# A change to a kernel

A Trainium2 kernel in Tile. Each change is traced through the code before it is run; then its result is given, and at the end why.

## The reference

~~~python
import jax, jax.numpy as jnp
from jax import lax
import numpy as np
D_MODEL = 1024
BATCH = 1
SEQ = 2048
DEPTH = 1
N_MIXERS = 2
MLSTM_HEADS = 4
MLSTM_DK = 128
MLSTM_DV = D_MODEL // MLSTM_HEADS
MLSTM_CHUNK = 128
QK_WIDTH = MLSTM_HEADS * MLSTM_DK
V_WIDTH = MLSTM_HEADS * MLSTM_DV
N_GATE_COLS = 4 * MLSTM_HEADS
MLSTM_IN_WIDTH = 2 * QK_WIDTH + 2 * V_WIDTH + N_GATE_COLS
FORGET_BIAS = 3.0
POOL_WINDOWS = (2, 4, 8, 16)
POOL_GROUPS = len(POOL_WINDOWS)
POOL_GROUP_WIDTH = D_MODEL // POOL_GROUPS
D_FF = 4 * D_MODEL
PLE_DIM = 256
N_MLSTM_LAYERS = (DEPTH + N_MIXERS - 1) // N_MIXERS
N_POOL_LAYERS = DEPTH // N_MIXERS
EPS = 1e-6
kernel_name = 'hybrid_mlstm_pool_encoder'
def rmsnorm(x, gain):
    x32 = x.astype(jnp.float32)
    y = x32 * lax.rsqrt(jnp.mean(jnp.square(x32), axis=-1, keepdims=True) + EPS)
    return (y * gain.astype(jnp.float32)).astype(x.dtype)
def mlstm_scan(q, k, v, i_pre, f_pre):
    B, H, S, DK = q.shape
    DV = v.shape[-1]
    L = MLSTM_CHUNK
    NC = S // L
    def chunks(t):
        return jnp.moveaxis(t.reshape((B, H, NC, L) + t.shape[3:]), 2, 0)
    qc, kc, vc = chunks(q), chunks(k), chunks(v)
    ic = chunks(i_pre)
    bc = jnp.cumsum(chunks(jax.nn.log_sigmoid(f_pre)), axis=-1)
    lower = jnp.tril(jnp.ones((L, L), dtype=bool))
    def step(carry, xs):
        C, n, m = carry
        q_, k_, v_, i_, b_ = xs
        b_last = b_[..., -1]
        log_d = jnp.where(lower, b_[..., :, None] - b_[..., None, :] + i_[..., None, :], -jnp.inf)
        log_inter = b_ + m[..., None]
        m_t = jnp.maximum(log_inter, jnp.max(log_d, axis=-1))
        d = jnp.exp(log_d - m_t[..., None])
        inter = jnp.exp(log_inter - m_t)
        s = jnp.einsum('bhtd,bhsd->bhts', q_, k_) * d
        num = jnp.einsum('bhts,bhsv->bhtv', s, v_) + inter[..., None] * jnp.einsum('bhtd,bhvd->bhtv', q_, C)
        den = jnp.sum(s, axis=-1) + inter * jnp.einsum('bhtd,bhd->bht', q_, n)
        h = num / jnp.maximum(jnp.abs(den), jnp.exp(-m_t))[..., None]
        log_w = b_last[..., None] - b_ + i_
        m_new = jnp.maximum(b_last + m, jnp.max(log_w, axis=-1))
        w = jnp.exp(log_w - m_new[..., None])
        decay = jnp.exp(b_last + m - m_new)
        C = decay[..., None, None] * C + jnp.einsum('bhsv,bhsd->bhvd', w[..., None] * v_, k_)
        n = decay[..., None] * n + jnp.einsum('bhs,bhsd->bhd', w, k_)
        return (C, n, m_new), h
    init = (jnp.zeros((B, H, DV, DK), jnp.float32),
            jnp.zeros((B, H, DK), jnp.float32),
            jnp.zeros((B, H), jnp.float32))
    _, hs = lax.scan(step, init, (qc, kc, vc, ic, bc))
    return jnp.moveaxis(hs, 0, 2).reshape(B, H, S, DV)
def mlstm_mixer(xn, w_in, b_gates, head_norm, w_out):
    B, S, _ = xn.shape
    u = xn @ w_in
    q, k, v, o, g = jnp.split(u, [QK_WIDTH, 2 * QK_WIDTH, 2 * QK_WIDTH + V_WIDTH,
                                  2 * QK_WIDTH + 2 * V_WIDTH], axis=-1)
    q = q.reshape(B, S, MLSTM_HEADS, MLSTM_DK).transpose(0, 2, 1, 3).astype(jnp.float32)
    k = (k.reshape(B, S, MLSTM_HEADS, MLSTM_DK).transpose(0, 2, 1, 3).astype(jnp.float32)
         * (MLSTM_DK ** -0.5))
    v = v.reshape(B, S, MLSTM_HEADS, MLSTM_DV).transpose(0, 2, 1, 3).astype(jnp.float32)
    g = g.reshape(B, S, 4, MLSTM_HEADS).astype(jnp.float32) + b_gates.astype(jnp.float32)
    g = g.transpose(2, 0, 3, 1)
    h_fwd = mlstm_scan(q, k, v, g[0], g[1])
    flip = lambda t: jnp.flip(t, axis=2)
    h_bwd = flip(mlstm_scan(flip(q), flip(k), flip(v), flip(g[2]), flip(g[3])))
    h = (h_fwd + h_bwd).transpose(0, 2, 1, 3)
    h = h * lax.rsqrt(jnp.mean(jnp.square(h), axis=-1, keepdims=True) + EPS)
    h = h * head_norm.astype(jnp.float32).reshape(MLSTM_HEADS, MLSTM_DV)
    h = h.reshape(B, S, V_WIDTH) * jax.nn.sigmoid(o.astype(jnp.float32))
    return h.astype(xn.dtype) @ w_out
def pool_mixer(xn, w_in, w_grp, scale, w_out):
    B, S, D = xn.shape
    u = (xn @ w_in).astype(jnp.float32)
    cs = jnp.concatenate([jnp.zeros((B, 1, D), jnp.float32), jnp.cumsum(u, axis=1)], axis=1)
    t = jnp.arange(S)
    pooled = []
    for gi, win in enumerate(POOL_WINDOWS):
        c0, c1 = gi * POOL_GROUP_WIDTH, (gi + 1) * POOL_GROUP_WIDTH
        lo = jnp.clip(t - win // 2, 0, S)
        hi = jnp.clip(t + win - win // 2, 0, S)
        csg = cs[:, :, c0:c1]
        mean = (csg[:, hi] - csg[:, lo]) / (hi - lo).astype(jnp.float32)[None, :, None]
        pooled.append(mean)
    y = jnp.concatenate(pooled, axis=-1) - u
    y = jnp.einsum('bsgc,gcd->bsgd', y.reshape(B, S, POOL_GROUPS, POOL_GROUP_WIDTH),
                   w_grp.astype(jnp.float32)).reshape(B, S, D)
    y = y * scale.astype(jnp.float32)
    return y.astype(xn.dtype) @ w_out
def sqrelu_mlp(xn, w1, w2):
    return jnp.square(jax.nn.relu(xn @ w1)) @ w2
def setup_inputs(seed: int = 0) -> dict:
    key = jax.random.key(seed)
    ks = jax.random.split(key, 24)
    def nrm(k, shape, fan_in):
        return jax.random.normal(k, shape, jnp.float32) * (fan_in ** -0.5)
    def gain(k, shape):
        return 1.0 + 0.05 * jax.random.normal(k, shape, jnp.float32)
    nA, nB = N_MLSTM_LAYERS, N_POOL_LAYERS
    gate_base = jnp.array([0.0, FORGET_BIAS, 0.0, FORGET_BIAS], jnp.float32)[None, :, None]
    return {
        'x': jax.random.normal(ks[0], (BATCH, SEQ, D_MODEL), jnp.float32),
        'p': jax.random.normal(ks[1], (DEPTH, BATCH, SEQ, PLE_DIM), jnp.float32),
        'norm_mix': gain(ks[2], (DEPTH, D_MODEL)),
        'norm_mlp': gain(ks[3], (DEPTH, D_MODEL)),
        'norm_ple': gain(ks[4], (DEPTH, D_MODEL)),
        'norm_final': gain(ks[5], (D_MODEL,)),
        'mlstm_w_in': nrm(ks[6], (nA, D_MODEL, MLSTM_IN_WIDTH), D_MODEL),
        'mlstm_b_gates': gate_base + 0.1 * jax.random.normal(ks[7], (nA, 4, MLSTM_HEADS), jnp.float32),
        'mlstm_head_norm': gain(ks[8], (nA, V_WIDTH)),
        'mlstm_w_out': nrm(ks[9], (nA, V_WIDTH, D_MODEL), V_WIDTH),
        'pool_w_in': nrm(ks[10], (nB, D_MODEL, D_MODEL), D_MODEL),
        'pool_w_grp': nrm(ks[11], (nB, POOL_GROUPS, POOL_GROUP_WIDTH, POOL_GROUP_WIDTH), POOL_GROUP_WIDTH),
        'pool_scale': gain(ks[12], (nB, D_MODEL)),
        'pool_w_out': nrm(ks[13], (nB, D_MODEL, D_MODEL), D_MODEL),
        'mlp_w1': nrm(ks[14], (DEPTH, D_MODEL, D_FF), D_MODEL),
        'mlp_w2': nrm(ks[15], (DEPTH, D_FF, D_MODEL), D_FF),
        'ple_w': nrm(ks[16], (DEPTH, PLE_DIM, D_MODEL), PLE_DIM),
        'ple_gate_w': nrm(ks[17], (DEPTH, D_MODEL, D_MODEL), D_MODEL),
        'ple_gate_b': 0.02 * jax.random.normal(ks[18], (DEPTH, D_MODEL), jnp.float32),
    }
def reference(x, p, norm_mix, norm_mlp, norm_ple, norm_final,
              mlstm_w_in, mlstm_b_gates, mlstm_head_norm, mlstm_w_out,
              pool_w_in, pool_w_grp, pool_scale, pool_w_out,
              mlp_w1, mlp_w2, ple_w, ple_gate_w, ple_gate_b):
    h = x
    for i in range(DEPTH):
        xn = rmsnorm(h, norm_mix[i])
        j = i // N_MIXERS
        if i % N_MIXERS == 0:
            mix = mlstm_mixer(xn, mlstm_w_in[j], mlstm_b_gates[j], mlstm_head_norm[j], mlstm_w_out[j])
        else:
            mix = pool_mixer(xn, pool_w_in[j], pool_w_grp[j], pool_scale[j], pool_w_out[j])
        h = h + mix
        h = h + sqrelu_mlp(rmsnorm(h, norm_mlp[i]), mlp_w1[i], mlp_w2[i])
        gate = jax.nn.sigmoid((rmsnorm(h, norm_ple[i]) @ ple_gate_w[i] + ple_gate_b[i]).astype(jnp.float32))
        h = h + (gate * (p[i] @ ple_w[i]).astype(jnp.float32)).astype(h.dtype)
    return rmsnorm(h, norm_final)
_drawn_inputs = setup_inputs
def setup_inputs(seed=0):
    import zlib
    import numpy as np
    out = dict(_drawn_inputs(seed))
    spreads = {}
    factors = {'norm_ple': 23.113, 'ple_gate_b': 57.812}
    for name, (base, spread) in spreads.items():
        noise = np.random.default_rng([zlib.crc32(name.encode()), seed]).standard_normal(out[name].shape)
        drawn = base * np.exp(spread * noise) if base else spread * noise
        out[name] = __import__('jax').numpy.asarray(drawn.astype(out[name].dtype))
    for name, factor in factors.items():
        out[name] = (out[name] * factor).astype(out[name].dtype)
    return out
~~~

## The kernel

This version passes the check below. Parts that the changes do not touch are left out, as marked.

~~~python
from contextlib import ExitStack
import concourse.bass as bass
import concourse.tile as tile
from concourse import mybir
from concourse.masks import make_identity
from concourse._compat import with_exitstack
F32 = mybir.dt.float32
F32R = mybir.dt.float32r
AF = mybir.ActivationFunctionType
ALU = mybir.AluOpType
AX = mybir.AxisListType
PSUM = bass.MemoryType.PSUM
DRAM = bass.MemoryType.DRAM
P = 128
S = 2048
D = 1024
KD = D // P
NC = S // P
H = 4
DK = 128
DV = 256
DVE = DV + 1
DVX = DV + 2
DFF = 4096
# ... lines 25 to 28 left out
QC, KC, VC, OC, GC = 0, 512, 1024, 2048, 3072
# ... lines 30 to 49 left out
):
    nc = tc.nc
    x, p, out = x[0], p[0, 0], out[0]
    w_in, w_out, w1, w2, ple_w, gate_w = (w[0] for w in (w_in, w_out, w1, w2, ple_w, gate_w))
    const = ctx.enter_context(tc.tile_pool(name="const", bufs=1))
    dram = ctx.enter_context(tc.tile_pool(name="dram", bufs=1, space=DRAM))
    psm = ctx.enter_context(tc.tile_pool(name="psm", bufs=1, space=PSUM))
    sb = ctx.enter_context(tc.tile_pool(name="sb", bufs=1))
    def ps_mm(name):
        return psm.tile([P, 512], F32, tag="mm", bufs=4, name=name)
    def ps_tr(name):
# ... lines 61 to 63 left out
    def Ht(name, shape, dt=F32):
        return sb.tile(shape, dt, tag="H", bufs=NH, name=name)
    def Ot(name, shape, dt=F32):
        return sb.tile(shape, dt, tag="O", bufs=NO, name=name)
    def St(name, shape, dt=F32):
        return sb.tile(shape, dt, tag="S", bufs=6, name=name)
    class Engine:
        def __init__(self, engine):
            self.engine, self.last, self.strict = engine, None, False
# ... lines 73 to 86 left out
    V, A, G, TE, SP = Engine(nc.vector), Engine(nc.scalar), nc.gpsimd, Engine(nc.tensor), nc.sync
# ... lines 88 to 95 left out
    def act(o_, i_, func, **kw):
        name = "sigmoid" if func == AF.Sigmoid else "exp_ln"
        if name == "exp_ln" and table["set"] != name:
            in_order(lambda: A.preload_act_table_set("natural_log_exp_and_others"))
        table["set"] = name
        in_order(lambda: A.activation(o_, i_, func, **kw))
# ... lines 102 to 107 left out
    gains = {nm: const.tile([P, KD], F32, name=f"g_{nm}") for nm in ("mix", "hn")}
    def gain_load(nm, g):
        SP.dma_start(gains[nm], g.rearrange("(k p) -> p k", p=P))
    kq_d = dram.tile([NC, P, 2, H, P], F32, name="kq_d")
    kt_d = dram.tile([NC * P, 4, P], F32, name="kt_d")
    g_d = dram.tile([NC, 16, P], F32, name="g_d")
    v_d = dram.tile([NC, P, D], F32, name="v_d")
    og_d = dram.tile([NC, P, KD, P], F32, name="og_d")
# ... lines 116 to 120 left out
    def weave(main, side):
        n, done = len(main), 0
        for i, f in enumerate(main):
            upto = -(-(i + 1) * len(side) // n)
            for g in side[done:upto]:
                g()
            done = upto
            f()
    def split(hi, lo, src, eng=None):
        A.copy(hi, src)
        (eng or V).tensor_tensor(lo, src, hi.bitcast(F32), op=ALU.subtract)
    def rstd(ss, n):
        T = lambda nm: sb.tile([P, 8], F32, tag=nm, bufs=3, name=nm)[:, :n]
# ... lines 134 to 136 left out
        act(y, y, AF.Exp, scale=-0.5)
        V.tensor_tensor(t, a, y, op=ALU.mult)
        V.tensor_tensor(t, t, y, op=ALU.mult)
        V.tensor_scalar(t, t, -0.5, 1.5, op0=ALU.mult, op1=ALU.add)
        V.tensor_tensor(y, y, t, op=ALU.mult)
        return y
    def small(nm, bufs=3):
        return sb.tile([P, 8], F32, tag=nm, bufs=bufs, name=nm)
    def mm3(ps, lh, ll, rh, rl, first, last, **kw):
        TE.matmul(ps, lh, rh, start=first, stop=False, **kw)
        TE.matmul(ps, lh, rl, start=False, stop=False, **kw)
        TE.matmul(ps, ll, rh, start=False, stop=last, **kw)
    class Weight:
# ... lines 150 to 157 stand in the diff
                SP.dma_start(self.st[..., at:at + n], src)
                at += n
        def prep(self, eng=None):
            self.hi = Ht("whi", self.shape, F32R)
            self.lo = Ht("wlo", self.shape, F32R)
            split(self.hi, self.lo, self.st, eng)
            self.st = None
    def cols_w(w, c0, n=P):
        return Weight(w[:, c0:c0 + n].rearrange("(k p) n -> p k n", p=P), [P, KD, n])
    def rows_w(w, r0):
        return Weight(w[r0:r0 + P, :], [P, D])
    class Job:
        def __init__(self, groups, weights=(), side=()):
            self.groups, self.weights, self.side = groups, list(weights), list(side)
            self.ready = False
            self.at = [[] for _ in self.groups]
    def run(jobs):
        def dma(i):
            if i < len(jobs):
                for w in jobs[i].weights:
                    w.dma()
        for i, j in enumerate(jobs):
# ... lines 180 to 187 left out
            nxt = [w.prep for w in jobs[i + 1].weights] if i + 1 < len(jobs) else []
# ... lines 189 to 194 left out
    class Prep:
        order = staticmethod(lambda z: z.rearrange("p (j t) -> p j t", j=4))
        rows = staticmethod(lambda d, t: d[t])
        def __init__(self, load, gain, raws=None):
            self.load, self.gain = load, gain
            self.raw = raws
            self.hi, self.lo, self.pair = [None] * KD, [None] * KD, []
        def dma(self):
            if self.raw is None:
                self.raw = []
                for j in range(4):
                    t = Ot("raw", [P, D])
                    SP.dma_start(t, self.load(j))
                    self.raw.append(t)
# ... lines 209 to 218 left out
        def scale(self):
# ... lines 220 to 243 left out
        def tr1(self, j):
            pts = []
            if self.hi[0] is None:
                for k in range(0, KD, 2):
                    hl = [Ht("xT", [P, 2, 512], F32R) for _ in range(2)]
# ... lines 249 to 258 left out
            for i in range(2):
                for g4 in range(2):
                    hi, lo = self.pair[g4 * 2 + i]
                    A.copy(hi[:, :, sl], pts[g4][:, i * 256:(i + 1) * 256].rearrange("p (k t) -> p k t", t=P))
                for g4 in range(2):
                    hi, lo = self.pair[g4 * 2 + i]
# ... lines 265 to 268 left out
    def shuffle(dst, m, srcs, tile_=Ht):
# ... lines 270 to 275 left out
    def shuffled(src, m, tile_=Ht):
        z = tile_("z", [P, 2, 512])
        SP.dma_start(z, src[8 * m:8 * m + 8].rearrange("(k b) i q e -> (b i) k (q e)", b=4))
        return z
# ... lines 280 to 284 left out
    class Early(Prep):
        order = staticmethod(by_tile)
        rows = staticmethod(lambda d, t: by_quad(d, t))
        def __init__(self, load, gain, name):
            super().__init__(load, gain)
            self.d = dram.tile([32, 32, 4, P], F32, name=name)
            self.z = [None] * 4
        def norm(self):
            ss = small("sse4")
            junk = Ht("junk", [P, D])
            for j in range(4):
                A.activation(junk, self.raw[j], AF.Square, scale=1.0 / 32.0, accum_out=ss[:, j:j + 1])
            r = rstd(ss[:, :4], 4)
            for j in range(4):
                V.tensor_scalar_mul(self.raw[j], self.raw[j], r[:, j:j + 1])
        def put(self, m):
            shuffle(self.d, m, [t[:, m * 256:(m + 1) * 256] for t in self.raw])
# ... lines 302 to 308 stand in the diff
            z = self.z[k // 2][:, k % 2]
            A.activation(t[:, 0], z, AF.Copy, scale=g)
            V.scalar_tensor_tensor(t[:, 1], z, g, t[:, 0].bitcast(F32), op0=ALU.mult, op1=ALU.subtract)
            self.hi[k], self.lo[k] = t[:, 0], t[:, 1]
        def early(self):
            return [self.dma, self.norm] + [lambda m=m: self.put(m) for m in range(4)]
        def gets(self):
            return [lambda m=m: self.get(m) for m in range(4)]
        def trs(self):
            return [lambda k=k: self.tr(k) for k in range(KD)]
    gcol = const.tile([P, P], F32, name="gcol")
# ... lines 320 to 325 stand in the diff
            ps = bank("psf")
            for k in range(KD):
                mm3(ps, w.hi[:, k], w.lo[:, k], pr.hi[k], pr.lo[k], k == 0, k == KD - 1)
            evac(pr.order(ps), c0)
        return f
    def as_(like, t):
        return t.rearrange("p c (q t) -> p c q t", q=4) if len(like.shape) == 4 else t
    kty = {}
    def store(c, dst, src):
        (SP if c >= 8 else G).dma_start(dst, src)
    def k_shuffle(t, h, c0):
# ... lines 337 to 347 left out
        def f(ps, c0):
            t = St("ev", [P, 4, P])
            tv = as_(ps, t)
            if qk == 0:
                A.activation(tv, ps, AF.Copy, scale=DK ** -0.5)
            else:
                V.tensor_copy(tv, ps)
            store(c0, kq_d[c0:c0 + 4, :, qk, h, :].rearrange("c p t -> p c t"), t)
            if qk == 0:
                k_shuffle(t, h, c0)
        return f
    def o_evac(j):
        def f(ps, c0):
            t = St("ev", [P, 4, P])
            act(as_(ps, t), ps, AF.Sigmoid)
            V.tensor_scalar_mul(t, t, gains["hn"][:, j:j + 1])
            store(c0, og_d[c0:c0 + 4, :, j, :].rearrange("c p t -> p c t"), t)
        return f
    def slab_job(prs, blk, col, evac, banks=(ps_mm, ps_mm)):
        w = cols_w(w_in, col)
        return Job([feat_group(w, prs[s], evac, blk * 8 + s * 4, banks[s]) for s in range(2)], [w])
    def v_groups(prs, blk, c0, n, ws, nk):
        gate = c0 + n == D
        def group(tt):
            def f():
                ps = ps_mm("psv")[:, :n + 16 * gate]
                pr = prs[tt // 4]
# ... lines 375 to 389 left out
                if gate:
                    if tt == 0:
                        gt[blk] = sb.tile([P, 8, 16], F32, tag="gt", name="gt")
# ... lines 393 to 404 left out
    def gate_rows(blk):
# ... lines 406 to 418 left out
    def gate_bias():
# ... lines 420 to 425 left out
    def gate_prep():
# ... lines 427 to 445 left out
        V.tensor_tensor(dn, dn, ru, op=ALU.mult)
        V.tensor_tensor(ln, ln, dn, op=ALU.subtract)
        lf = z(8)
        V.scalar_tensor_tensor(lf, F, 0.0, ln, op0=ALU.min, op1=ALU.subtract)
# ... lines 450 to 452 left out
        for o_, l_, n_ in zip(dirs(b), dirs(lf), dirs(ones)):
            V.tensor_tensor_scan(o_, n_, l_, 0.0, op0=ALU.mult, op1=ALU.add)
        V.tensor_tensor(g, I, b, op=ALU.subtract)
        gmax = sm[:, 2:3]
        V.tensor_reduce(gmax, g, axis=AX.X, op=ALU.max)
        rec = sb.tile([64, 3, NC + 1], F32, tag="rec", name="rec")
        V.memset(rec, 0.0)
        for d in range(2):
            rows = slice(32 * d, 32 * d + 4)
            prt = slice(64 * d, 64 * d + 64)
            bl = b[prt, P - 1:P] if d == 0 else b[prt, 0:1]
# ... lines 464 to 474 left out
        V.tensor_tensor(ml, m0, gmax, op=ALU.max)
# ... lines 476 to 494 left out
        V.tensor_tensor(em, b, M, op=ALU.add)
        act(em, em, AF.Exp, scale=-1.0)
# ... lines 497 to 503 left out
    def kt_load(c, tile_=St):
# ... lines 505 to 507 left out
    def wk_of(kt, d, c):
        wk = Ht("wk", [P, 2, H, P], F32R)
        hi, lo = wk[:, 0].rearrange("p h (a j) -> p h a j", a=4), wk[:, 1].rearrange("p h (a j) -> p h a j", a=4)
# ... lines 511 to 516 left out
    def v_load(c):
        t = Ht("vst", [P, D])
        SP.dma_start(t, v_d[c])
        return t.rearrange("p (h v) -> p h v", h=H)
    def v_split(t, eng=None, m=G):
        r = [Ht("vh", [P, H, DVX], F32R), Ht("vl", [P, H, DVX], F32R)]
        for hl in range(2):
            m.memset(r[hl][:, :, DV:DVX].bitcast(F32), 0.0)
        m.memset(r[0][:, :, DV:DV + 1].bitcast(F32), 1.0)
        split(r[0][:, :, 0:DV], r[1][:, :, 0:DV], t, eng)
        return r
# ... lines 528 to 534 stand in the diff
                V.tensor_copy(Cn[:, h, :], pu)
            else:
                V.scalar_tensor_tensor(Cn[:, h, :], C[:, h, :], dcb[:, i:i + 1], pu, op0=ALU.mult, op1=ALU.add)
        return Cn
    cbw = {}
    def bwd_steps(c):
        s = {}
        def load():
            s["kt"] = kt_load(c, Ot)
            s["v"] = v_load(c)
        def one():
            s["vx"] = v_split(s["v"], m=V)
            s["wk"] = wk_of(s["kt"], 1, c)
        def two():
            cbw["C"] = state_update(cbw.get("C"), s["wk"], s["vx"], 1, c)
            r = [Ht(nm, [P, H, DVX], F32R) for nm in ("Chi", "Clo")]
            split(r[0], r[1], cbw["C"])
# ... lines 552 to 557 stand in the diff
        def __init__(self, c):
            self.c = c
        def dma(self):
            c = self.c
            self.kq = Ht("kq", [P, 2, H, P])
            SP.dma_start(self.kq, kq_d[c])
            self.mb = Ht("mb", [P, 2, H, P])
            SP.dma_start(self.mb, nm_d[c].partition_broadcast(P))
            self.ib = Ht("ib", [P, 2, H, P])
            SP.dma_start(self.ib, in_d[c].partition_broadcast(P))
# ... lines 568 to 599 left out
        def weights(self):
# ... lines 601 to 652 left out
        def transposes(self):
# ... lines 654 to 656 left out
            for g4 in range(2):
                pt = ps_tr("pth")
# ... lines 659 to 662 left out
                V.tensor_tensor(self.og[:, ks], pt.rearrange("p (k t) -> p k t", t=P), self.og[:, ks], op=ALU.mult)
                split(self.hi[:, ks], self.lo[:, ks], self.og[:, ks], V)
        def out(self, n):
            ps = ps_mm("pso")
            sl = slice(n * 512, (n + 1) * 512)
            for k in range(KD):
                mm3(ps, self.hi[:, k], self.lo[:, k], wo[k].hi[:, sl], wo[k].lo[:, sl], k == 0, k == KD - 1)
# ... lines 670 to 751 stand in the diff
            self.q, self.p0 = q, p0
        def dma(self):
            n, p0 = self.n, self.p0
            if n > 2:
                self.r = []
                for c in range(2):
                    t = Ht("hst", [P, n, 256])
                    SP.dma_start(t, hid_d[self.q, :, c, p0:p0 + n])
                    self.r.append(t)
            else:
                t = Ht("hst", [P, 2, n, 256])
                self.r = [t[:, 0], t[:, 1]]
                SP.dma_start(t, hid_d[self.q, :, :, p0:p0 + n])
    class Right2:
        def __init__(self, p):
            self.p, self.ops = p, {}
        def dma(self):
            self.r = []
            for j in range(2):
                t = Ht("wst", [P, 2, 512])
                SP.dma_start(t, w2[(2 * self.p + j) * P:(2 * self.p + j + 1) * P, :].rearrange("p (l n) -> p l n", l=2))
                self.r.append(t)
        def preps(self):
# ... lines 775 to 784 left out
            def op(names, src):
                def f():
                    t = src()
                    hl = hi_lo(t.shape)
                    split(hl[0], hl[1], t)
                    for i, nm in enumerate(names):
                        self.ops[nm] = tuple(x[:, i] if len(names) > 1 else x for x in hl)
                return f
            return [t12, op(["B11"], lambda: self.r[0][:, 0]), t34, op(["B21", "B22"], lambda: self.r[1]),
                    op(["T1", "T2"], lambda: self.t[0]), op(["T3", "T4"], lambda: self.t[1])]
    class Rights:
        def __init__(self, pairs):
# ... lines 797 to 813 stand in the diff
            s = {}
            def load():
                s["raw"] = Ot("raw", [P, D])
                SP.dma_start(s["raw"], h1_d[t])
            def norm():
                xs, ss = Ht("xs", [P, D]), small("ss1")
                A.activation(xs, s["raw"], AF.Square, scale=1.0 / 32.0, accum_out=ss[:, 0:1])
                r = rstd(ss[:, :1], 1)
                V.scalar_tensor_tensor(xs, s["raw"], r[:, 0:1], rowc["mlp"], op0=ALU.mult, op1=ALU.mult)
                s["xs"] = xs
            def tr():
                z = Ot("zt", [P, KD, P])
# ... lines 826 to 834 left out
        def zload(self, nm):
            j, l = int(nm[1]) - 1, int(nm[2]) - 1
            for m in range(2):
                t = Ht("z", [P, 2, 512])
                k = 4 * j + 2 * m
                SP.dma_start(t, x0_d[l, k:k + 2].rearrange("k p t -> p k t"))
                self.z[nm, m] = t
# ... lines 842 to 846 left out
                    V.tensor_tensor(z[nm, m], z["B22", m], z["B12" if nm == "T3" else "T1", m], op=sub_)
                elif nm == "T1":
                    z["T1", m] = z["B12", m]
                    V.tensor_tensor(z["T1", m], z["T1", m], z["B11", m], op=sub_)
                else:
                    z["T4", m] = z["B21", m]
                    V.tensor_tensor(z["T4", m], z["T4", m], z["T2", m], op=sub_)
# ... lines 854 to 862 left out
    class Tokens1(Right1):
        rows = staticmethod(by_quad)
        def __init__(self):
            super().__init__()
            self.e = [Early_row(lambda j, s=s: h1_d[8 + s * 4 + j], None, f"mlp{s}_d") for s in range(2)]
        def at(self, nm, m, tile_=Ht):
            return shuffled(self.e[int(nm[2]) - 1].d, 2 * (int(nm[1]) - 1) + m, tile_)
        def sums(self, m):
# ... lines 871 to 874 left out
            def t():
                t3 = Ot("z", [P, 2, 512])
                G.tensor_tensor(t3, s["B22"], s["B12"], op=sub_)
                G.tensor_tensor(s["B12"], s["B12"], s["B11"], op=sub_)
                G.tensor_tensor(s["B22"], s["B22"], s["B12"], op=sub_)
                G.tensor_tensor(s["B21"], s["B21"], s["B22"], op=sub_)
                for i, x_ in enumerate((s["B12"], s["B22"], t3, s["B21"])):
                    G.dma_start(tz_d[i, m], x_)
            return [load, t]
        def zload(self, nm):
            for m in range(2):
                if nm[0] == "B":
                    self.z[nm, m] = shuffled(self.e[int(nm[2]) - 1].d, 2 * (int(nm[1]) - 1) + m, Ot)
# ... lines 888 to 914 stand in the diff
            q = blk * 4 + l * 2
            SP.dma_start(hid_d[q:q + 2, :, i, f].rearrange("q p t -> p q t"), t.rearrange("p (q t) -> p q t", q=2))
        def sq(t):
            V.scalar_tensor_tensor(t, t, 0.0, t, op0=ALU.max, op1=ALU.mult)
        def after(i, ps):
            if i in (0, 2, 3):
                e[i] = St("e", [P, 512])
                A.copy(e[i], ps)
            elif i == 6:
                t = St("e", [P, 512])
                A.activation(t, ps, AF.Relu)
# ... lines 926 to 932 left out
        left = Left1(f)
        return Job7(left, B_, 4, after, left.preps(G))
    def down_job(q, pairs, rows):
# ... lines 936 to 938 left out
        def after(i, ps):
# ... lines 940 to 952 left out
        left = Left2(q, pairs[0].p, len(pairs))
# ... lines 954 to 959 left out
    class Early_p:
        def __init__(self, t0):
            self.t0 = t0
            self.d = dram.tile([8, 32, 4, P], F32, name=f"p{t0}_d")
        def dma(self):
            self.raw = Ht("praw", [P, 4, PLE])
            if self.t0 >= NC // 2:
                SP.dma_start(self.raw, p[self.t0 * P:(self.t0 + 4) * P, :].rearrange("(j t) n -> t j n", t=P))
            else:
                for j in range(4):
                    SP.dma_start(self.raw[:, j], by_quad(p.rearrange("(c t) n -> c t n", t=P), self.t0 + j))
# ... lines 971 to 973 left out
        def get(self):
            self.z = shuffled(self.d, 0)
        def split(self):
            self.hi, self.lo = Ht("pTh", [P, 2, 512], F32R), Ht("pTl", [P, 2, 512], F32R)
            split(self.hi, self.lo, self.z)
    class Tok:
        def __init__(self, t, pt):
            self.t, self.pt = t, pt
# ... lines 982 to 1019 left out
        def fin(self):
            V.tensor_tensor(self.ss[:, 2:3], self.ss[:, 0:1], self.ss[:, 1:2], op=ALU.add)
            r = rstd(self.ss[:, 2:3], 1)
            parts = 2 if self.t == NC - 1 else 1
            for n in range(parts):
                sl = slice(n * D // parts, (n + 1) * D // parts)
                V.scalar_tensor_tensor(self.h2[:, sl], self.h2[:, sl], r[:, 0:1], rowc["nf"][:, sl], op0=ALU.mult, op1=ALU.mult)
                if self.t < NC - 2:
                    G.dma_start(ple_rows(out_t, self.t)[..., sl], self.h2[:, sl])
                else:
                    for i in range(4):
                        (SP if i < 2 else A).dma_start(ple_rows(out_t, self.t)[i, :, sl], self.h2[32 * i:32 * i + 32, sl])
    def x_tile(t):
        return x[t * P:(t + 1) * P, :]
    pa = {1: [Prep(lambda j, s=s: x_tile(8 + s * 4 + j), gains["mix"]) for s in range(2)],
          0: [Early(lambda j, s=s: x_tile(s * 4 + j), gains["mix"], f"mix{s}_d") for s in range(2)]}
    jobs = {}
# ... lines 1037 to 1042 stand in the diff
    o, q = jobs[0, "o"], jobs[0, "q"]
# ... lines 1044 to 1051 stand in the diff
    p0 = pa[1][0]
    p0.dma1(0)
    rowc["mix"] = Ht("row_mix", [P, D])
    SP.dma_start(rowc["mix"], norm_mix[0].partition_broadcast(P))
    v0.weights[0].dma()
    p0.dma1(1)
    for w in v0.weights[1:]:
        w.dma()
# ... lines 1060 to 1078 left out
    gain_load("hn", head_norm[0])
    p0.tr1(2)
    p0.norm1(3)
    p1.square(2)
    p1.square(3)
    p1.scale()
    v0g[2]()
# ... lines 1086 to 1102 stand in the diff
    bw = []
    for c in range(NC - 1, 0, -1):
        bw.append(bwd_steps(c))
    steps = [bw[0][0]]
    for i, s in enumerate(bw):
        nl = bw[i + 1][0] if i + 1 < len(bw) else (lambda: None)
        steps += [lambda s=s, nl=nl: (nl(), s[1]()), s[2]]
    o = jobs[0, "o"]
    u1g = list(u1.groups)
    u1.groups = [u1g[0], steps[0], u1g[1], lambda: gate_col("w", wcol), u1g[2], steps[1], u1g[3],
                 lambda: weave(u1g[4:], [steps[2], lambda: (gate_col("g", gcol), gate_col("em", ecol))] + steps[3:8])]
# ... lines 1114 to 1116 left out
    for at, f in zip(slots, steps[8:]):
# ... lines 1118 to 1121 left out
    def step(c, nm):
# ... lines 1123 to 1132 left out
        if n2:
            f |= {"d": n2.dma, "p": n2.pre}
        return f.get(nm, lambda: None)
    TR = (
        "D1 a0 D c0 o6a a1 o6b o7a v0 p0 S0 a2 o7b b0 c1 e0 d_ S k0 w0 a3 q0 b1 c2 p_ a4 n0 c3 e s d1 d2 sl k w a5 "
        "n1 v b2 q m d c4 a6 me b3 c5 p a7").split()
    z = ch[0]
    tr = {"o6a": o[6].groups[0], "o6b": o[6].groups[1], "o7a": o[7].groups[0], "o7b": o[7].groups[1], "D": z.dma, "D1": z.dma1, "p0": z.pre, "v0": z.split_v,
          "e0": z.exps, "S0": z.scores, "k0": z.wk_split, "w0": z.weights, "q0": z.q_split,
          "d_": ch[1].dma, "p_": ch[1].pre}
# ... lines 1143 to 1148 stand in the diff
    def row_load(nm, src):
        rowc[nm] = Ht(f"row_{nm}", [P, D])
        SP.dma_start(rowc[nm], src.partition_broadcast(P))
    XC = 6
    tp = {c: x0.steps(c - XC) for c in range(XC, XC + 8)}
    tp[XC][0] = lambda f=tp[XC][0]: (row_load("mlp", norm_mlp[0]), f())
    ORDER_1 = "n0 d1 s e T c6 S n1 d2 k w c7 q sl m v d o0 o1 me".split()
    ORDER_X = "n0 d1 s e T S p1 q n1 xt d2 k xl w sl m v d o0 o1 me xn".split()
    for c in range(1, NC - 1):
        for nm in ORDER_X if c in tp or c - 1 in tp else ORDER if c > 1 else ORDER_1:
# ... lines 1159 to 1174 left out
    for nm in TAIL:
        extra[nm]() if nm in extra else step(NC - 1, nm)()
    order = [bn for _, bn, _ in SEVEN]
    for i, nm in enumerate(order[3:]):
        u0.post[i].append(lambda nm=nm: x0.split(nm))
    u0.post[1].insert(0, lambda: x0.sums("T4"))
    u0.post[0][:0] = [lambda: l.out(0), lambda: l.out(1)]
    side = [lambda: row_load("mlp", norm_mlp[0])] + [f for e in x1.e for f in e.early()]
# ... lines 1183 to 1187 left out
    for i, nm in enumerate(order):
        lastu.post[i].append(lambda nm=nm: x1.split(nm))
# ... lines 1190 to 1204 left out
    for pr in pairs[:2]:
# ... lines 1206 to 1219 left out
    for s, fs in late.items():
# ... lines 1221 to 1254 left out
def kernel(**inputs):
# ... lines 1256 to 1260 left out
    for name in _INS:
        a = _np.ascontiguousarray(inputs[name])
        arrays[f"in_{name}"] = a
        args.append(nc.dram_tensor(f"in_{name}", a.shape, mybir.dt.from_np(a.dtype), kind="ExternalInput").ap())
# ... lines 1265 to 1269 left out
~~~

## The check

Each version is built for the chip and then run in the instruction-level simulator with its race detector on. The run must end, and the outputs must be finite and agree with the reference within bounds. A version can fail by a data race, a semaphore race, a deadlock, NaN or inf, wrong values, a read of memory that it has not written, or a refusal by the build. The simulator fills memory that was never written with NaN and refuses most reads of bytes that still belong to an earlier tile. Tile gives a tile its slot at its first write; tiles of one tag take their slots in the order in which the code first writes them, while other ready work may be reordered; a deadlock over slots is found when the kernel is built.

## Change 1, to the kernel above

~~~diff
--- before.py
+++ after.py
@@ -150,8 +150,8 @@
         def __init__(self, src, shape):
             self.srcs = src if isinstance(src, list) else [src]
             self.shape = shape
-        def dma(self):
-            self.st = Ht("wst", self.shape)
+        def dma(self, tile_=None):
+            self.st = (tile_ or Ht)("wst", self.shape)
             at = 0
             for src in self.srcs:
                 n = src.shape[-1]
@@ -302,7 +302,7 @@
             if m == 3:
                 self.raw = None
         def get(self, m):
-            self.z[m] = shuffled(self.d, m)
+            self.z[m] = shuffled(self.d, m, Ot)
         def tr(self, k):
             t = Ht("xT", [P, 2, 512], F32R)
             g = self.gain[:, k:k + 1]
@@ -320,6 +320,111 @@
     wcol = const.tile([P, P], F32, name="wcol")
     ecol = const.tile([P, P], F32, name="ecol")
     dcb = const.tile([P, P], F32, name="dcb")
+    NF = DFF // P
+    NQ = S // 256
+    SEVEN = [("A11", "B11", 0), ("A12", "B21", 2), ("S2", "T2", 0), ("S1", "T1", 1), ("S3", "T3", 0),
+             ("S4", "B22", 1), ("A22", "T4", 0)]
+    sub_, add_ = ALU.subtract, ALU.add
+    def products(A_, B_, n, after):
+        ps = [None] * 3
+        def product(i, an, bn, bk):
+            def f():
+                first = ps[bk] is None
+                if first:
+                    ps[bk] = (ps_mm, ps_mm, ps_tr)[bk]("p" + "abc"[bk])
+                for k in range(n):
+                    ah, al = A_.get(an, k)
+                    bh, bl = B_.get(bn, k)
+                    mm3(ps[bk], ah, al, bh, bl, first and k == 0, k == n - 1, skip_group_check=not first)
+                after(i, ps[bk])
+            return f
+        return [product(i, *s) for i, s in enumerate(SEVEN)]
+    def hi_lo(shape):
+        n = 1
+        for s in shape[1:]:
+            n *= s
+        if n <= 512:
+            t = Ht("op", [P, 2] + list(shape[1:]), F32R)
+            return t[:, 0], t[:, 1]
+        return Ht("op", shape, F32R), Ht("op", shape, F32R)
+    class Left:
+        def __init__(self, n):
+            self.n, self.ops = n, {}
+        def preps(self, eng, eng2=None):
+            n, eng2 = self.n, eng2 or eng
+            def alloc():
+                if n > 2:
+                    self.s = [Ht("sa", [P, 2, n, P]) for _ in range(2)]
+                else:
+                    t = Ht("sa", [P, 4, n, P])
+                    self.s = [t[:, 0:2], t[:, 2:4]]
+            def s12():
+                alloc()
+                (r1, r2), s = self.r, self.s[0]
+                eng.tensor_tensor(s[:, 0], r1[:, :, P:], r2[:, :, P:], op=add_)
+                eng.tensor_tensor(s[:, 1], s[:, 0], r1[:, :, :P], op=sub_)
+            def s34():
+                (r1, r2), s = self.r, self.s
+                eng2.tensor_tensor(s[1][:, 0], r1[:, :, :P], r1[:, :, P:], op=sub_)
+                eng2.tensor_tensor(s[1][:, 1], r2[:, :, :P], s[0][:, 1], op=sub_)
+            def op(names, src, cut):
+                def f():
+                    t = src()
+                    hl = hi_lo(t.shape)
+                    split(hl[0], hl[1], t)
+                    for i, nm in enumerate(names):
+                        self.ops[nm] = lambda k, i=i: tuple(cut(x, i, k) for x in hl)
+                return f
+            by_col = lambda x, i, k: x[:, k, i * P:(i + 1) * P]
+            by_row = lambda x, i, k: x[:, i, k]
+            return [s12, op(["A11"], lambda: self.r[0][:, :, :P], by_col),
+                    op(["A12", "A22"], lambda: self.r[1], by_col), s34,
+                    op(["S1", "S2"], lambda: self.s[0], by_row),
+                    op(["S3", "S4"], lambda: self.s[1], by_row)]
+        def get(self, nm, k):
+            return self.ops[nm](k)
+    class LeftW(Left):
+        def __init__(self, w, c0):
+            super().__init__(4)
+            self.w, self.c0 = w, c0
+        def dma(self):
+            self.r = []
+            for j in range(2):
+                t = Ot("wst", [P, 4, 256])
+                SP.dma_start(t, self.w[j * 512:j * 512 + 512, self.c0:self.c0 + 256].rearrange("(k p) n -> p k n", p=P))
+                self.r.append(t)
+    class Right1:
+        def __init__(self):
+            self.z, self.ops = {}, {}
+        def split(self, nm):
+            for m in range(2):
+                hl = hi_lo([P, 2, 512])
+                split(hl[0], hl[1], self.z[nm, m])
+                self.ops[nm, m] = hl
+        def get(self, nm, k):
+            hi, lo = self.ops[nm, k // 2]
+            return hi[:, k % 2], lo[:, k % 2]
+    class Job7:
+        def __init__(self, left, B_, n, after, prep=None):
+            self.left, self.groups = left, products(left, B_, n, after)
+            self.prep = left.preps(V) if prep is None else prep
+            self.side, self.post = [], [[] for _ in self.groups]
+    def run7(jobs):
+        def dma(i):
+            if i < len(jobs):
+                jobs[i].left.dma()
+        for i, j in enumerate(jobs):
+            if i == 0:
+                dma(1)
+            dma(i + 2)
+            nxt = jobs[i + 1].prep if i + 1 < len(jobs) else []
+            def both(g, post):
+                def f():
+                    g()
+                    for h in post:
+                        h()
+                return f
+            weave([both(g, p_) for g, p_ in zip(j.groups, j.post)], nxt + j.side)
     gt = {}
     def feat_group(w, pr, evac, c0, bank=ps_mm):
         def f():
@@ -528,7 +633,7 @@
     def state_update(C, wk, vx, d, c):
         Cn = Ht("Cn", [P, H, DVX])
         for h in range(H):
-            pu = (ps_tr if d == 1 and h % 2 else ps_mm)("pu")[:, :DVX]
+            pu = (ps_tr if (h % 2 if d == 1 else h < 2) else ps_mm)("pu")[:, :DVX]
             mm3(pu, wk[:, 0, h], wk[:, 1, h], vx[0][:, h], vx[1][:, h], True, True)
             i = d * 64 + h * NC + c
             if C is None:
@@ -552,6 +657,99 @@
             for i in range(2):
                 G.dma_start(cb_d[c - 1, :, i], r[i].bitcast(F32))
         return [load, one, two]
+    ta_d = dram.tile([4, 2, P, 2, 512], F32, name="ta_d")
+    class TokensA(Right1):
+        def __init__(self, prs):
+            super().__init__()
+            self.prs = prs
+        def parts(self, nm, k):
+            pr, k = self.prs[int(nm[2]) - 1], k + 4 * (int(nm[1]) - 1)
+            return pr.hi[k], pr.lo[k]
+        def get(self, nm, k):
+            return self.parts(nm, k) if nm[0] == "B" else super().get(nm, k)
+        def make(self, m):
+            s = {}
+            def new(nm):
+                s[nm] = Ot("z", [P, 2, 512])
+            def store(nm):
+                G.dma_start(ta_d[int(nm[1]) - 1, m], s[nm])
+            def t1():
+                new("T1")
+                for i in range(2):
+                    t, (h2, l2), (h1, l1) = s["T1"][:, i], self.parts("B12", 2 * m + i), self.parts("B11", 2 * m + i)
+                    d = St("d", [P, 512])
+                    V.tensor_tensor(t, h2.bitcast(F32), h1.bitcast(F32), op=sub_)
+                    V.tensor_tensor(d, l2.bitcast(F32), l1.bitcast(F32), op=sub_)
+                    V.tensor_tensor(t, t, d, op=add_)
+                store("T1")
+            def less(nm, a, b):
+                def f():
+                    new(nm)
+                    for i in range(2):
+                        t = s[nm][:, i]
+                        if a[0] == "T":
+                            for n_, x_ in enumerate(self.parts(b, 2 * m + i)):
+                                V.tensor_tensor(t, s[a][:, i] if n_ == 0 else t, x_.bitcast(F32), op=sub_)
+                        else:
+                            h_, l_ = self.parts(a, 2 * m + i)
+                            V.tensor_tensor(t, h_.bitcast(F32), s[b][:, i], op=sub_)
+                            V.tensor_tensor(t, t, l_.bitcast(F32), op=add_)
+                    store(nm)
+                return f
+            return [t1, less("T2", "B22", "T1"), less("T3", "T2", "B11"), less("T4", "B21", "T2")]
+        def zload(self, nm):
+            for m in range(2):
+                self.z[nm, m] = Ot("z", [P, 2, 512])
+                SP.dma_start(self.z[nm, m], ta_d[int(nm[1]) - 1, m])
+    def pair_job(B_, blk, col, finish, scale=None):
+        e = {}
+        def after(i, ps):
+            t = St("ev", [P, 512])
+            if i in (0, 2, 3, 6):
+                if scale is None:
+                    A.copy(t, ps)
+                else:
+                    A.activation(t, ps, AF.Copy, scale=scale)
+                if i < 6:
+                    e[i] = t
+                else:
+                    finish(t, 1, 0)
+            else:
+                t = e.pop({1: 0, 4: 3, 5: 2}[i])
+                if scale is None:
+                    V.tensor_tensor(t, ps, t, op=add_)
+                else:
+                    V.scalar_tensor_tensor(t, ps, scale, t, op0=ALU.mult, op1=add_)
+                finish(t, *{1: (0, 0), 4: (1, 1), 5: (0, 1)}[i])
+        left = LeftW(w_in, col)
+        return Job7(left, B_, 4, after, left.preps(G))
+    def kq_pair(B_, blk, qk, hp):
+        yy = {}
+        def finish(t, i, l):
+            h, c0 = 2 * hp + i, blk * 8 + 4 * l
+            t = t.rearrange("p (c t) -> p c t", c=4)
+            SP.dma_start(kq_d[c0:c0 + 4, :, qk, h, :].rearrange("c p t -> p c t"), t)
+            if qk:
+                return
+            if l not in yy:
+                yy[l] = [Ht("y", [P, 2, 8, 2, 32]), 0]
+            y = yy[l][0]
+            for m in range(2):
+                V.transpose(y[:, m, :, i, :], t[:, 2 * m:2 * m + 2].rearrange("p c (b i) -> p (c b) i", i=32))
+            yy[l][1] += 1
+            if yy[l][1] == 2:
+                for m in range(2):
+                    for a in range(4):
+                        G.dma_start(kt_d[(c0 + 2 * m) * P:(c0 + 2 * m + 2) * P, a, 64 * hp:64 * hp + 64].rearrange("(b i) e -> i b e", i=32),
+                                    y[32 * a:32 * a + 32, m].rearrange("i b h j -> i b (h j)"))
+        return pair_job(B_, blk, (QC if qk else KC) + hp * 256, finish, None if qk else DK ** -0.5)
+    def o_pair(B_, blk, jp):
+        def finish(t, i, l):
+            j, c0 = 2 * jp + i, blk * 8 + 4 * l
+            act(t, t, AF.Sigmoid)
+            V.tensor_scalar_mul(t, t, gains["hn"][:, j:j + 1])
+            SP.dma_start(og_d[c0:c0 + 4, :, j, :].rearrange("c p t -> p c t"), t.rearrange("p (c t) -> p c t", c=4))
+        return pair_job(B_, blk, OC + jp * 256, finish)
     wo = [rows_w(w_out, k * P) for k in range(KD)]
     class Chunk:
         Cf = Cs = None
@@ -670,82 +868,12 @@
             V.tensor_tensor(self.xt[:, sl], ps, self.xt[:, sl], op=ALU.add)
             if n == 1:
                 SP.dma_start(h1_d[self.c], self.xt)
-    NF = DFF // P
-    NQ = S // 256
-    SEVEN = [("A11", "B11", 0), ("A12", "B21", 2), ("S2", "T2", 0), ("S1", "T1", 1), ("S3", "T3", 0),
-             ("S4", "B22", 1), ("A22", "T4", 0)]
-    sub_, add_ = ALU.subtract, ALU.add
     hid_d = dram.tile([NQ, P, 2, NF // 2, 256], F32, name="hid_d")
     x0_d = dram.tile([2, KD, P, 512], F32, name="x0_d")
     tz_d = dram.tile([4, 2, P, 2, 512], F32, name="tz_d")
-    def products(A_, B_, n, after):
-        ps = [None] * 3
-        def product(i, an, bn, bk):
-            def f():
-                first = ps[bk] is None
-                if first:
-                    ps[bk] = (ps_mm, ps_mm, ps_tr)[bk]("p" + "abc"[bk])
-                for k in range(n):
-                    ah, al = A_.get(an, k)
-                    bh, bl = B_.get(bn, k)
-                    mm3(ps[bk], ah, al, bh, bl, first and k == 0, k == n - 1, skip_group_check=not first)
-                after(i, ps[bk])
-            return f
-        return [product(i, *s) for i, s in enumerate(SEVEN)]
-    def hi_lo(shape):
-        n = 1
-        for s in shape[1:]:
-            n *= s
-        if n <= 512:
-            t = Ht("op", [P, 2] + list(shape[1:]), F32R)
-            return t[:, 0], t[:, 1]
-        return Ht("op", shape, F32R), Ht("op", shape, F32R)
-    class Left:
-        def __init__(self, n):
-            self.n, self.ops = n, {}
-        def preps(self, eng, eng2=None):
-            n, eng2 = self.n, eng2 or eng
-            def alloc():
-                if n > 2:
-                    self.s = [Ht("sa", [P, 2, n, P]) for _ in range(2)]
-                else:
-                    t = Ht("sa", [P, 4, n, P])
-                    self.s = [t[:, 0:2], t[:, 2:4]]
-            def s12():
-                alloc()
-                (r1, r2), s = self.r, self.s[0]
-                eng.tensor_tensor(s[:, 0], r1[:, :, P:], r2[:, :, P:], op=add_)
-                eng.tensor_tensor(s[:, 1], s[:, 0], r1[:, :, :P], op=sub_)
-            def s34():
-                (r1, r2), s = self.r, self.s
-                eng2.tensor_tensor(s[1][:, 0], r1[:, :, :P], r1[:, :, P:], op=sub_)
-                eng2.tensor_tensor(s[1][:, 1], r2[:, :, :P], s[0][:, 1], op=sub_)
-            def op(names, src, cut):
-                def f():
-                    t = src()
-                    hl = hi_lo(t.shape)
-                    split(hl[0], hl[1], t)
-                    for i, nm in enumerate(names):
-                        self.ops[nm] = lambda k, i=i: tuple(cut(x, i, k) for x in hl)
-                return f
-            by_col = lambda x, i, k: x[:, k, i * P:(i + 1) * P]
-            by_row = lambda x, i, k: x[:, i, k]
-            return [s12, op(["A11"], lambda: self.r[0][:, :, :P], by_col),
-                    op(["A12", "A22"], lambda: self.r[1], by_col), s34,
-                    op(["S1", "S2"], lambda: self.s[0], by_row),
-                    op(["S3", "S4"], lambda: self.s[1], by_row)]
-        def get(self, nm, k):
-            return self.ops[nm](k)
-    class Left1(Left):
+    class Left1(LeftW):
         def __init__(self, f):
-            super().__init__(4)
-            self.f = f
-        def dma(self):
-            self.r = []
-            for j in range(2):
-                t = Ot("wst", [P, 4, 256])
-                SP.dma_start(t, w1[j * 512:j * 512 + 512, self.f * 256:self.f * 256 + 256].rearrange("(k p) n -> p k n", p=P))
-                self.r.append(t)
+            super().__init__(w1, f * 256)
     class Left2(Left):
         def __init__(self, q, p0, n):
             super().__init__(n)
@@ -797,17 +925,6 @@
             self.pairs = pairs
         def get(self, nm, k):
             return self.pairs[k].ops[nm]
-    class Right1:
-        def __init__(self):
-            self.z, self.ops = {}, {}
-        def split(self, nm):
-            for m in range(2):
-                hl = hi_lo([P, 2, 512])
-                split(hl[0], hl[1], self.z[nm, m])
-                self.ops[nm, m] = hl
-        def get(self, nm, k):
-            hi, lo = self.ops[nm, k // 2]
-            return hi[:, k % 2], lo[:, k % 2]
     class Tokens0(Right1):
         rows = staticmethod(lambda d, t: d[t])
         def steps(self, t):
@@ -888,27 +1005,6 @@
                 else:
                     self.z[nm, m] = Ot("z", [P, 2, 512])
                     SP.dma_start(self.z[nm, m], tz_d[int(nm[1]) - 1, m])
-    class Job7:
-        def __init__(self, left, B_, n, after, prep=None):
-            self.left, self.groups = left, products(left, B_, n, after)
-            self.prep = left.preps(V) if prep is None else prep
-            self.side, self.post = [], [[] for _ in self.groups]
-    def run7(jobs):
-        def dma(i):
-            if i < len(jobs):
-                jobs[i].left.dma()
-        for i, j in enumerate(jobs):
-            if i == 0:
-                dma(1)
-            dma(i + 2)
-            nxt = jobs[i + 1].prep if i + 1 < len(jobs) else []
-            def both(g, post):
-                def f():
-                    g()
-                    for h in post:
-                        h()
-                return f
-            weave([both(g, p_) for g, p_ in zip(j.groups, j.post)], nxt + j.side)
     def up_job(blk, B_, f):
         e = {}
         def put(t, i, l):
@@ -1037,6 +1133,8 @@
     seq = []
     for b in (1, 0):
         jobs[b, "v"] = v_jobs(pa[b], b)
+        if b == 1:
+            continue
         jobs[b, "k"] = [slab_job(pa[b], b, KC + h * P, kq_evac(0, h)) for h in range(H)]
         jobs[b, "q"] = [slab_job(pa[b], b, QC + h * P, kq_evac(1, h), (ps_mm, (ps_tr, ps_mm)[b])) for h in range(H)]
         jobs[b, "o"] = [slab_job(pa[b], b, OC + j * P, o_evac(j)) for j in range(KD)]
@@ -1044,8 +1142,11 @@
     qa = Job([j.groups[0] for j in q], [w for j in q for w in j.weights])
     qb = Job([j.groups[1] for j in q])
     fin = Job([], o[6].weights + o[7].weights)
-    seq = [j for nm in "vkqo" for j in jobs[1, nm]]
-    seq += [jobs[0, "v"][1], jobs[0, "v"][0]] + jobs[0, "k"] + o[:6] + [qa, fin]
+    xa = TokensA(pa[1])
+    kp, qp, op_ = [[f(xa, 1, *x_) for x_ in xs_] for f, xs_ in (
+        (kq_pair, [(0, 0), (0, 1)]), (kq_pair, [(1, 0), (1, 1)]), (o_pair, [(0,), (1,), (2,), (3,)]))]
+    pairs1 = kp + qp + op_
+    seq = [jobs[0, "v"][1], jobs[0, "v"][0]] + jobs[0, "k"] + o[:6] + [qa, fin]
     strict(V, A, TE)
     v0 = jobs[1, "v"][0]
     v0.ready = True
@@ -1086,17 +1187,29 @@
     p0.tr1(3)
     strict()
     v0.groups = [lambda: weave(v0g[3:4], pa[1][1].steps()[2:])] + v0g[4:]
-    jobs[1, "k"][0].side.append(lambda: gate_rows(1))
-    jobs[1, "k"][1].side.append(gate_bias)
-    for nm, pr in (("k", pa[0][0]), ("q", pa[0][1])):
+    pairs1[0].side.append(lambda: gate_rows(1))
+    pairs1[1].side.append(gate_bias)
+    for n, pr in ((0, pa[0][0]), (2, pa[0][1])):
         e = pr.early()
-        for j, f in zip(jobs[1, nm], (e[0:1], e[1:2], e[2:4], e[4:6])):
-            j.side += f
-    o = jobs[1, "o"]
-    o[5].side += pa[0][0].gets()
-    o[6].groups, o[7].groups = [o[6].groups[0], o[7].groups[0]], [o[6].groups[1], o[7].groups[1]]
-    o[6].weights, o[7].weights = o[6].weights + o[7].weights, []
-    o[7].side += pa[0][0].trs() + pa[0][1].gets()
+        pairs1[n].side += e[0:2]
+        pairs1[n + 1].side += e[2:6]
+    order = [bn for _, bn, _ in SEVEN]
+    f1, f2 = pairs1[0], pairs1[-1]
+    vj = jobs[1, "v"][1]
+    mk = [xa.make(m) for m in range(2)]
+    vj.side += [f for i in range(4) for f in (mk[0][i], mk[1][i])]
+    vj.side += [f1.left.dma, lambda: xa.zload("T2"), lambda: xa.zload("T1")] + f1.prep[:3] + [lambda: xa.split("T2")] + f1.prep[3:] + [
+        lambda: xa.split("T1")]
+    f1.post[0] += [lambda: xa.zload("T3"), lambda: xa.zload("T4")]
+    f1.post[1] += [lambda: xa.split("T3")]
+    f1.post[2] += [lambda: xa.split("T4")]
+    w0 = jobs[0, "v"][1].weights
+    pairs1[-2].side += pa[0][0].gets()
+    pairs1[-2].side += [lambda w=w: w.dma(Ot) for w in w0[:3]]
+    t0, t1 = pa[0][0].trs(), pa[0][1].gets()
+    for i, fs in enumerate(([w0[0].prep, w0[1].prep] + t0[:2], t0[2:6], t0[6:] + [w0[2].prep, lambda: w0[3].dma(Ot)], t1[:2] + [lambda: w0[4].dma(Ot)],
+                            t1[2:], [w0[3].prep], [w0[4].prep])):
+        f2.post[i] += fs
     u1, u0 = jobs[0, "v"]
     u0.groups = [lambda: weave(u0g[:4], pa[0][1].trs())] + (u0g := list(u0.groups))[4:9] + [
         lambda: gate_rows(0)] + u0g[9:10] + [gate_prep] + u0g[10:]
@@ -1143,6 +1256,9 @@
     tr |= {f"b{i}": g for i, g in enumerate(qb.groups)}
     tr |= {f"a{i}": w.dma for i, w in enumerate(wo)} | {f"c{i}": w.prep for i, w in enumerate(wo)}
     fin.groups = [tr[nm] if nm in tr else step(0, nm) for nm in TR]
+    run([v0, vj])
+    run7(pairs1)
+    jobs[0, "v"][1].ready = True
     run(seq)
     x0, x1 = Tokens0(), Tokens1()
     up = [[up_job(b, (x0, x1)[b], f) for f in range(NF // 2)] for b in range(2)]
~~~

### Trace

1. Hunks in order.
 - `Weight.dma` gains `tile_`, so `wst` can take tag O.
 - `Early.get` moves `z` from tag H to tag O.
 - `SEVEN`, `products`, `Left`, `Right1`, `Job7` and `run7` move up. `LeftW` generalises `Left1`.
 - `state_update` takes `ps_tr` for `h < 2` when `d == 0`.
 - New: `ta_d`, `TokensA`, `pair_job`, `kq_pair`, `o_pair`.
 - The block-1 k, q and o slab jobs become eight `Job7`s run by `run7(pairs1)`, with `run([v0, vj])` before and `run(seq)` after.
 - The side work (Early, gates, first weights of `u0`) is redistributed.

2. Algebra of the seven products. `LeftW.dma` puts contraction rows 0..511 in `r[0]` and 512..1023 in `r[1]`. Output columns 0..127 and 128..255 give row index 1 and 2 of A. Then S1 = A21+A22, S2 = S1-A11, S3 = A11-A21, S4 = A12-S2.
 On the right, T1 = B12-B11 and T2 = B22-T1. `less("T3", "T2", "B11")` gives B22-B12+B11-B11 = B22-B12, which is T3. T4 = B21-T2.
 Bank a goes P1, then P1+S2T2 (i=2), then +S3T3 (i=4), then +A22T4 (i=6). Bank b holds S1T1, then +S4B22. Bank c holds A12B21.

3. Do the evacuations match? i=1 adds e[0] to bank c: C11, `(0, 0)`. i=4 adds e[3] to bank a: C22, `(1, 1)`. i=5 adds e[2] to bank b: C12, `(0, 1)`. i=6 takes bank a alone: C21, `finish(t, 1, 0)`. All four are right. For k, the saved copies are already scaled and `scalar_tensor_tensor(t, ps, scale, t, mult, add_)` scales only `ps`, so the scale is applied once.

4. Operands by name. `parts("B21", k)` gives `prs[0].hi[k + 4]`: token half 1, contraction half 2. B12 is `prs[1]`, k 0..3. This agrees with the slab group, which used `pr.hi[k]` against `cols_w`'s "(k p) n". Plain `Prep` has natural token order, so column l*512 + c*128 + t is chunk 8+4l+c, as `c0 = blk * 8 + 4 * l` says. The low parts enter with the right sign: T1 adds l2-l1, T3 subtracts both parts, T2 and T4 add `l_`.

5. Is every T written before it is read? `mk` interleaves T1, T1, T2, T2, T3, T3, T4, T4 in `vj.side`, and each stores into its own `ta_d[i, m]`. `zload("T2")` and `zload("T1")` follow in that list. T3 and T4 load in `f1.post[0]` and split in `post[1]` and `post[2]`, ahead of products 4 and 6. T2 and T1 split in `vj`, ahead of products 2 and 3. The DRAM tile carries the G-to-SP dependency through Tile. The hi and lo tiles of `pa[1][1]` finish in `v0`'s woven `steps()[2:]`, before `vj`.

6. PSUM flags. Only the first matmul of each bank tile starts a group; later products pass `start=False`. The Trainium skill says a matmul without the first flag adds where the bit is set, engine reads leave the bits alone, and a synchronised mid-group read is allowed. Each product covers all 128 x 512 of its bank, so all bits are set. Per job that is two `mm` tiles and one `tr` tile; two adjacent jobs fit the four `mm` slots.

7. K layout. `V.transpose` works on 32x32 blocks: input [P, 8, 32] at feature 32a+j, block (c b), column i; output y[32a+i, m, (c b), head, j]. The DMA writes row (c0+2m)*128 + 32b + i, slot a, column 64hp + 32*head + j. `wk_of` views the tile it writes as "p h (a j)", so within a head slot a and column j land at feature 32a+j, as needed. Both heads arrive for l=0 at i=1 and i=6, and for l=1 at i=4 and i=5; the count of 2 stores only then. The row ranges of l and m are disjoint and cover chunks 8 to 15.

8. Can tag O deadlock? `NO` is in a part left out, so live counts are formed. In `vj`: T tiles at most about 6, then two `wst` plus four `z`. In `pairs1[0]`: left tiles of jobs 1 and 2 (4) plus T3 and T4 (4) give 8. Its side list has 6+1+2 = 9 entries over 7 groups; `Early.dma` is entry 8, reached at group 5, after the splits of T3 and T4 and after job 1's preps. `pairs1[1]` then holds 4 raw plus about 4 left tiles. In `pairs1[-2]`: no further left DMA; after the six preps, 4 `z` and 3 `wst` make 7. In `f2`, `post[0]` frees two `wst` and z[0], `post[1]` frees z[1] and z[2], `post[2]` frees z[3] and the third `wst`, and only then come the second gets. Peak about 8. `Tokens1` already loads its z tiles in tag O beside `LeftW`-style tiles, a similar load.

9. Tag H. `pa[1]` holds 16 tiles; the four of B12 are free after `make`, leaving 12. The T operands add 16, so 28. Left operands are 1+2+2+2 = 7; with the next job's built as the current ones are freed, plus `sa`, about 11 or 12. Total near 40, plus up to two `y` and a short-lived temporary. The up phase with `Tokens1` holds 7 x 4 = 28 right-hand tiles and the same left pattern. In `f2` no next job exists: after group 0, B11 and A11 free five tiles and `post[0]` takes 4 (`whi`, `wlo`) and 2 (`xT`), giving 28+7-5+6 = 36. Later posts follow later frees: B21 after group 1, T2 after 2, T1 after 3. No excess appears, though `NH` is unseen.

10. `St`: at most two saved `e` tiles, the current result and DMAs in flight, within 6. For i = 1, 4, 5, `t = St("ev", ...)` is made and then rebound unwritten. A tile gets its slot at its first write, so it takes none and nothing reads it.

11. The `run` hand-over. `v0` was already started with `ready = True` after its own DMAs and preps; now `jobs[0, "v"][1]` is treated alike. `w0` is that job's weight list. w0[0..2] are loaded in `pairs1[-2]` and prepped in posts 0 and 2; w0[3] is loaded in post 2 and prepped in 5; w0[4] is loaded in 3 and prepped in 6. Whether the list has exactly five entries, and how `run` fetches job 1, is left out; `run7`'s `dma(1)` at `i == 0` suggests the latter. `run7` does not fetch job 0, but `vj.side` calls `f1.left.dma` and all six `f1.prep`.

12. Is any `wst` wider than an O slot? A slot takes the largest tile of its tag. The width of the gate weight is left out, so this space sum cannot be formed.

13. `state_update`: `ps_tr` is cut to `DVX` columns as the `d == 1` path does, and V evacuates each `pu` at once, so it keeps no slot. Engine legality: G's new tensor ops touch only SBUF; V reads one PSUM input; the in-place sigmoid keeps one shape. `act` tracks the table set, and the Early `rstd` calls precede the sigmoid pairs.

14. Weighing. The algebra, names, layout and order of writes close. The riskiest new access is the reuse of `pa[1]`'s hi and lo beside the T operands in tag H, closed by the frees in step 9. What remains is unseen slot counts and the five-weight assumption. The forecast is a pass, with deadlock over slots as the main alternative.

Verdict before the run: it passes the check (chance of passing: 75 in 100).

### Result

The version passed the check.

## Why change 1 passed

A near version gave wrong values:

~~~text
output 0 (1, 2048, 1024): relative error 2.830e-01 (under 2e-2 is asked for); farthest at (0, 1096, 363): 1.1923414468765259 for -2.0097219944000244
~~~

From that version to this one:

~~~diff
--- before.py
+++ after.py
@@ -697,5 +697,5 @@
                     store(nm)
                 return f
-            return [t1, less("T2", "B22", "T1"), less("T3", "T2", "B11"), less("T4", "T2", "B21")]
+            return [t1, less("T2", "B22", "T1"), less("T3", "T2", "B11"), less("T4", "B21", "T2")]
         def zload(self, nm):
             for m in range(2):
~~~

The most fragile place is the sign convention shared by `SEVEN` and `TokensA.make`. Bank a is never subtracted from: `mm3` only accumulates `S2`·`T2`, `S3`·`T3` and `A22`·`T4` onto `A11`·`B11`. The last corner, evacuated by `finish(t, 1, 0)`, is right only if T4 = B21 - T2.

In `less`, the branch depends on which name comes first. With `a[0] == "T"` it computes `s[a]` minus the high and low parts of `b`. Otherwise it computes `h_` minus `s[b]`, then adds `l_`. So `less("T4", "B21", "T2")` gives B21 - T2, low part included.

The near version's `less("T4", "T2", "B21")` takes the other branch and gives T2 - B21, exactly the negative. Product 6 then subtracts A22·(B21 - T2), and the second column half is wrong for tokens 1024 to 1535 in every block-1 k, q and o pair. The values stay finite, as in the message: relative error 2.830e-01 against 2e-2. Its farthest entry, token 1096, lies in that range, in chunk 8; the recurrences also spread the error. The near version differs in this line alone, so its run pins the cause. The rule comes from the code's product table and `less`.

The trace in hindsight. The forecast was right. Steps 2 and 3 decided it: they derive T4 = B21 - T2 and place the last bank a result at `finish(t, 1, 0)`; step 4 gets the low parts.

Step 9 is false where "the four of B12 are free after `make`": `vj`'s own groups take `pr = prs[tt // 4]`, so the tiles of `pa[1][1]` stay operands until `vj`'s second-half token groups, past `make`. The later sum, 28+7-5+6 = 36, stands for `f2`.

Steps 8 and 9 rested on unseen `NO` and `NH`, step 11 on a guess about `run` and on five weights, step 12 on an unseen width, step 5 on `steps()`. The pass settles these for the build and simulator; on the chip, not run.

To carry over. When a Strassen-Winograd product table only adds into PSUM, derive each operand's sign from the table and trace it through every branch of the helper that forms it; swapping the arguments of a difference negates one product if, like T4, it feeds no other operand.
